# Start of the input projection: bank assignment for the x transposes, early splitting of the first weight slices, and early accumulation for row tiles 0 to 3

A Trainium2 kernel in raw Bass, reviewed for correctness before it was run.

## The reference

~~~python
import math
import jax, jax.numpy as jnp
from jax import lax
import numpy as np
D_MODEL = 1024
BATCH = 1
SEQ = 1024
DEPTH = 1
MIX_WIDTH = D_MODEL
ATT_WIDTH = MIX_WIDTH // 2
SGU_WIDTH = MIX_WIDTH - ATT_WIDTH
DIFF_HEADS = 4
DIFF_HEAD_DIM = ATT_WIDTH // DIFF_HEADS // 2
DIFF_VALUE_DIM = 2 * DIFF_HEAD_DIM
ROPE_DIM = DIFF_HEAD_DIM // 4
ROPE_THETA = 500000.0
QBLOCK = 128
SGU_GROUPS = 4
SGU_GROUP_WIDTH = SGU_WIDTH // SGU_GROUPS
CHUNK = 128
Q_COLS = DIFF_HEADS * 2 * DIFF_HEAD_DIM
K_COLS = DIFF_HEADS * 2 * DIFF_HEAD_DIM
V_COLS = DIFF_HEADS * DIFF_VALUE_DIM
IN_COLS = Q_COLS + K_COLS + V_COLS + 2 * SGU_WIDTH
N_GROUPS = 4
EXPERTS_PER_GROUP = 8
N_EXPERTS = N_GROUPS * EXPERTS_PER_GROUP
TOP_K_IN_GROUP = 2
D_FF_EXPERT = D_MODEL // 2
RMS_EPS = 1e-6
NEG_INF = -1e30
kernel_name = "hymba_diffattn_sgu_hmoe_layer"
def rms_norm(x, g):
    xf = x.astype(jnp.float32)
    y = xf * lax.rsqrt(jnp.mean(xf * xf, axis=-1, keepdims=True) + RMS_EPS)
    return (y * g.astype(jnp.float32)).astype(x.dtype)
def layer_norm(x, g, b):
    xf = x.astype(jnp.float32)
    mu = jnp.mean(xf, axis=-1, keepdims=True)
    xc = xf - mu
    y = xc * lax.rsqrt(jnp.mean(xc * xc, axis=-1, keepdims=True) + RMS_EPS)
    return (y * g.astype(jnp.float32) + b.astype(jnp.float32)).astype(x.dtype)
def rope_tables(positions):
    inv_freq = ROPE_THETA ** (-jnp.arange(0, ROPE_DIM, 2, dtype=jnp.float32) / ROPE_DIM)
    ang = positions.astype(jnp.float32)[..., None] * inv_freq
    return jnp.cos(ang), jnp.sin(ang)
def apply_partial_rope(x, cos, sin):
    half = ROPE_DIM // 2
    c = cos[:, :, None, None, :]
    s = sin[:, :, None, None, :]
    x1 = x[..., :half].astype(jnp.float32)
    x2 = x[..., half:ROPE_DIM].astype(jnp.float32)
    r1 = (x1 * c - x2 * s).astype(x.dtype)
    r2 = (x1 * s + x2 * c).astype(x.dtype)
    return jnp.concatenate([r1, r2, x[..., ROPE_DIM:]], axis=-1)
def diff_attention(q, k, v, lam):
    B, S, H, _, d = q.shape
    nb = S // QBLOCK
    kt = k.transpose(0, 2, 3, 1, 4)
    vt = v.transpose(0, 2, 1, 3)
    qb = q.transpose(0, 2, 3, 1, 4).reshape(B, H, 2, nb, QBLOCK, d).transpose(3, 0, 1, 2, 4, 5)
    key_pos = jnp.arange(S)
    def block(args):
        q_blk, i = args
        s = jnp.einsum('bhmqd,bhmkd->bhmqk', q_blk, kt, preferred_element_type=jnp.float32)
        q_pos = i * QBLOCK + jnp.arange(QBLOCK)
        mask = key_pos[None, :] <= q_pos[:, None]
        s = jnp.where(mask, s, NEG_INF)
        p = jax.nn.softmax(s, axis=-1)
        a = p[:, :, 0] - lam * p[:, :, 1]
        return jnp.einsum('bhqk,bhkv->bhqv', a.astype(vt.dtype), vt)
    out = lax.map(block, (qb, jnp.arange(nb)))
    return out.transpose(1, 0, 3, 2, 4).reshape(B, S, H, DIFF_VALUE_DIM)
def spatial_gating(u, v, ln_g, ln_b, w_s, b_s):
    B, S, _ = v.shape
    nc = S // CHUNK
    vn = layer_norm(v, ln_g, ln_b)
    vc = vn.reshape(B, nc, CHUNK, SGU_GROUPS, SGU_GROUP_WIDTH)
    w = w_s * jnp.tril(jnp.ones((CHUNK, CHUNK), dtype=w_s.dtype))
    s = jnp.einsum('gts,bcsgd->bctgd', w, vc) + b_s.T[None, None, :, :, None]
    return u * s.reshape(B, S, SGU_WIDTH)
def hier_moe(h, wg, bg, we, be, w_gate, w_up, w_down):
    B, S, D = h.shape
    T = B * S
    xt = h.reshape(T, D)
    g_logits = (xt @ wg).astype(jnp.float32) + bg.astype(jnp.float32)
    g_probs = jax.nn.softmax(g_logits, axis=-1)
    p_grp, grp = lax.top_k(g_probs, 1)
    e_logits = ((xt @ we).astype(jnp.float32) + be.astype(jnp.float32)).reshape(T, N_GROUPS, EXPERTS_PER_GROUP)
    e_logits = jnp.take_along_axis(e_logits, grp[:, :, None], axis=1)[:, 0]
    top_logit, top_e = lax.top_k(e_logits, TOP_K_IN_GROUP)
    gates = p_grp * jax.nn.softmax(top_logit, axis=-1)
    flat_id = (grp * EXPERTS_PER_GROUP + top_e).reshape(-1)
    order = jnp.argsort(flat_id)
    tok = order // TOP_K_IN_GROUP
    xs = xt[tok]
    sizes = jnp.bincount(flat_id, length=N_EXPERTS).astype(jnp.int32)
    hg = lax.ragged_dot(xs, w_gate, sizes)
    hu = lax.ragged_dot(xs, w_up, sizes)
    ys = lax.ragged_dot(jax.nn.silu(hg) * hu, w_down, sizes)
    ys = ys * gates.reshape(-1)[order][:, None].astype(ys.dtype)
    out = jnp.zeros((T, D), dtype=ys.dtype).at[tok].add(ys)
    return out.reshape(B, S, D)
def setup_inputs(seed: int = 0) -> dict:
    key = jax.random.key(seed)
    ks = jax.random.split(key, 24)
    f32 = jnp.float32
    L = DEPTH
    def nrm(k, shape, scale):
        return jax.random.normal(k, shape, f32) * scale
    x = jax.random.normal(ks[0], (BATCH, SEQ, D_MODEL), f32)
    offset = jax.random.randint(ks[1], (BATCH, 1), 0, 4096, dtype=jnp.int32)
    positions = (offset + jnp.arange(SEQ, dtype=jnp.int32)[None, :]).astype(jnp.int32)
    return {
        "x": x,
        "positions": positions,
        "norm_mix_g": 1.0 + nrm(ks[2], (L, D_MODEL), 0.02),
        "w_in": nrm(ks[3], (L, D_MODEL, IN_COLS), D_MODEL ** -0.5),
        "q_norm_g": 1.0 + nrm(ks[4], (L, DIFF_HEAD_DIM), 0.02),
        "k_norm_g": 1.0 + nrm(ks[5], (L, DIFF_HEAD_DIM), 0.02),
        "lambda_q1": nrm(ks[6], (L, DIFF_HEAD_DIM), 0.1),
        "lambda_k1": nrm(ks[7], (L, DIFF_HEAD_DIM), 0.1),
        "lambda_q2": nrm(ks[8], (L, DIFF_HEAD_DIM), 0.1),
        "lambda_k2": nrm(ks[9], (L, DIFF_HEAD_DIM), 0.1),
        "diff_out_norm_g": 1.0 + nrm(ks[10], (L, DIFF_VALUE_DIM), 0.02),
        "sgu_ln_g": 1.0 + nrm(ks[11], (L, SGU_WIDTH), 0.02),
        "sgu_ln_b": nrm(ks[12], (L, SGU_WIDTH), 0.02),
        "sgu_w": nrm(ks[13], (L, SGU_GROUPS, CHUNK, CHUNK), 0.5 * CHUNK ** -0.5),
        "sgu_b": 1.0 + nrm(ks[14], (L, SGU_GROUPS, CHUNK), 0.01),
        "sgu_out_norm_g": 1.0 + nrm(ks[15], (L, SGU_GROUPS, SGU_GROUP_WIDTH), 0.02),
        "w_out": nrm(ks[16], (L, MIX_WIDTH, D_MODEL), MIX_WIDTH ** -0.5),
        "norm_ffn_g": 1.0 + nrm(ks[17], (L, D_MODEL), 0.02),
        "router_group_w": nrm(ks[18], (L, D_MODEL, N_GROUPS), D_MODEL ** -0.5),
        "router_group_b": nrm(ks[19], (L, N_GROUPS), 0.01),
        "router_expert_w": nrm(ks[20], (L, D_MODEL, N_EXPERTS), D_MODEL ** -0.5),
        "router_expert_b": nrm(ks[21], (L, N_EXPERTS), 0.01),
        "expert_w_gate": nrm(ks[22], (L, N_EXPERTS, D_MODEL, D_FF_EXPERT), D_MODEL ** -0.5),
        "expert_w_up": nrm(jax.random.fold_in(ks[22], 1), (L, N_EXPERTS, D_MODEL, D_FF_EXPERT), D_MODEL ** -0.5),
        "expert_w_down": nrm(ks[23], (L, N_EXPERTS, D_FF_EXPERT, D_MODEL), D_FF_EXPERT ** -0.5),
    }
def reference(x, positions, norm_mix_g, w_in, q_norm_g, k_norm_g, lambda_q1, lambda_k1,
              lambda_q2, lambda_k2, diff_out_norm_g, sgu_ln_g, sgu_ln_b, sgu_w, sgu_b,
              sgu_out_norm_g, w_out, norm_ffn_g, router_group_w, router_group_b,
              router_expert_w, router_expert_b, expert_w_gate, expert_w_up, expert_w_down):
    B, S, _ = x.shape
    cos, sin = rope_tables(positions)
    scale = DIFF_HEAD_DIM ** -0.5
    h = x
    for l in range(DEPTH):
        lambda_init = 0.8 - 0.6 * math.exp(-0.3 * l)
        hn = rms_norm(h, norm_mix_g[l])
        proj = hn @ w_in[l]
        q, k, v, su, sv = jnp.split(
            proj, [Q_COLS, Q_COLS + K_COLS, Q_COLS + K_COLS + V_COLS, Q_COLS + K_COLS + V_COLS + SGU_WIDTH], axis=-1)
        q = q.reshape(B, S, DIFF_HEADS, 2, DIFF_HEAD_DIM)
        k = k.reshape(B, S, DIFF_HEADS, 2, DIFF_HEAD_DIM)
        v = v.reshape(B, S, DIFF_HEADS, DIFF_VALUE_DIM)
        q = apply_partial_rope(rms_norm(q, q_norm_g[l]), cos, sin) * scale
        k = apply_partial_rope(rms_norm(k, k_norm_g[l]), cos, sin)
        lam = (jnp.exp(jnp.sum(lambda_q1[l].astype(jnp.float32) * lambda_k1[l].astype(jnp.float32)))
               - jnp.exp(jnp.sum(lambda_q2[l].astype(jnp.float32) * lambda_k2[l].astype(jnp.float32)))
               + lambda_init)
        att = diff_attention(q, k, v, lam)
        att = rms_norm(att, diff_out_norm_g[l]) * (1.0 - lambda_init)
        att = att.reshape(B, S, ATT_WIDTH)
        su = jax.nn.gelu(su, approximate=False)
        sv = jax.nn.gelu(sv, approximate=False)
        sg = spatial_gating(su, sv, sgu_ln_g[l], sgu_ln_b[l], sgu_w[l], sgu_b[l])
        sg = rms_norm(sg.reshape(B, S, SGU_GROUPS, SGU_GROUP_WIDTH), sgu_out_norm_g[l]).reshape(B, S, SGU_WIDTH)
        mix = jnp.concatenate([att, sg], axis=-1)
        h = h + mix @ w_out[l]
        hn = rms_norm(h, norm_ffn_g[l])
        h = h + hier_moe(hn, router_group_w[l], router_group_b[l], router_expert_w[l], router_expert_b[l],
                         expert_w_gate[l], expert_w_up[l], expert_w_down[l])
    return h
_drawn_inputs = setup_inputs
def setup_inputs(seed=0):
    import zlib
    import numpy as np
    out = dict(_drawn_inputs(seed))
    spreads = {}
    factors = {'q_norm_g': 3.97,
     'k_norm_g': 3.273,
     'lambda_q1': 3.238,
     'lambda_k2': 6.891,
     'diff_out_norm_g': 10.377,
     'sgu_ln_g': 113.301,
     'sgu_ln_b': 145.698,
     'sgu_b': 200.0,
     'sgu_out_norm_g': 9.292,
     'router_group_b': 25.046,
     'router_expert_b': 24.66,
     'norm_ffn_g': 5.072}
    for name, (base, spread) in spreads.items():
        noise = np.random.default_rng([zlib.crc32(name.encode()), seed]).standard_normal(out[name].shape)
        drawn = base * np.exp(spread * noise) if base else spread * noise
        out[name] = __import__('jax').numpy.asarray(drawn.astype(out[name].dtype))
    for name, factor in factors.items():
        out[name] = (out[name] * factor).astype(out[name].dtype)
    return out
~~~

## The kernel before

This version passed the check below.

Parts that the change does not touch are left out, as marked.

~~~python
from contextlib import ExitStack
import numpy as np
import concourse.bass as bass
from concourse import mybir
ALU = mybir.AluOpType
ACT = mybir.ActivationFunctionType
AX = mybir.AxisListType
F32 = mybir.dt.float32
F32R = mybir.dt.float32r
BF16 = mybir.dt.bfloat16
I32 = mybir.dt.int32
P = 128
BANK = 512
KB = 1024
D = 1024
SEQ = 1024
T = SEQ // P
KD = D // P
H = 4
DH = 64
QK = 2 * H
ROPE = DH // 4
HALF = ROPE // 2
THETA = 500000.0
G = 4
WB = 512
NB_IN = 5
EPS = 1e-6
LAMBDA_INIT = 0.2
NEG = -1e30
NG, EG = 4, 8
NE = NG * EG
F = 512
OVER = 2 * SEQ // P - 1
NT = NE + OVER + 2
NTHR = SEQ // P - 1
ROUNDS = ((0, 2), (2, 6), (6, OVER))
EMPTY = 1 << 20
SV, SU, Q, K, V = range(5)
COLUMN = {Q: 0, K: 1, V: 2, SU: 3, SV: 4}
STEPS = NB_IN * KD
CHUNKS = 6
AHEAD = 5
CHUNK = 3 * D * F // CHUNKS // P
PROBS = 3
RAW, RING = 8, 4
def build(nc, x, positions, norm_mix_g, w_in, q_norm_g, k_norm_g, lambda_q1, lambda_k1, lambda_q2,
          lambda_k2, diff_out_norm_g, sgu_ln_g, sgu_ln_b, sgu_w, sgu_b, sgu_out_norm_g, w_out,
          norm_ffn_g, router_group_w, router_group_b, router_expert_w, router_expert_b,
          expert_w_gate, expert_w_up, expert_w_down, out):
    ctx = ExitStack()
    with ctx:
        hn2_dram = nc.dram_tensor("hn2_rows", [SEQ, D], F32).ap()
        y_dram = nc.dram_tensor("expert_rows", [2 * SEQ, D], F32).ap()
        base = -(-nc.sbuf_base // 64) * 64
        A = base + 31 * KB
        B = A + 64 * KB
        C = B + 80 * KB
        at_const = [base]
        def place(name, shape, dt, offset):
            return nc.alloc_sbuf_tensor_at(name, shape, dt, offset=offset)
        def const(name, shape, dt):
            size = int(np.prod(shape[1:])) * (2 if dt == BF16 else 4)
            t = place(name, shape, dt, at_const[0])
            at_const[0] += -(-size // 32) * 32
            assert at_const[0] <= A, name
            return t
        ident = const("ident", [P, P], F32)
        identb = const("identb", [P, P], BF16)
        causal = const("causal", [P, P], BF16)
        earlier = const("earlier", [P, P], BF16)
        onesb = const("onesb", [P, P], BF16)
        at_gmix = at_const[0]
        gmix = const("gmix", [P, D], F32)
        gffn = const("gffn", [P, D], F32)
        at_ln = at_const[0]
        lng = const("lng", [P, WB], F32)
        lnb = const("lnb", [P, WB], F32)
        gsgu = const("gsgu", [P, WB], F32)
        gatt = const("gatt", [P, P], F32)
        gq = const("gq", [P, DH], F32)
# ... lines 82 to 109 left out
        mixc = const("mixc", [P, H * T], F32)
        hn_hi = place("hn_hi", [P, KD, SEQ], F32R, A)
        hn_lo = place("hn_lo", [P, KD, SEQ], F32R, A + 32 * KB)
        qT = place("qT", [P, H, SEQ], F32, A)
        kT = place("kT", [P, H, SEQ], F32, A + 16 * KB)
# ... lines 115 to 127 left out
        xin = place("xin", [P, T, D], F32, B + 40 * KB)
        xs = place("xs", [P, 2, D], F32, B + 16 * KB)
        sq1 = place("sq1", [P, D], F32, B + 24 * KB)
        wsm = place("wsm", [P, G, P], F32, B + 32 * KB)
# ... lines 132 to 134 left out
        mix_lo = [place(f"mix_lo{i}", [P, KD, P], F32R, B + (16 * (1 - i) + 4) * KB) for i in range(2)]
        w_raw = place("w_raw", [P, RAW, WB], F32, C)
        w_hi = place("w_hi", [P, RING, WB], F32R, C + 16 * KB)
        w_lo = place("w_lo", [P, RING, WB], F32R, C + 24 * KB)
        wo_raw = place("wo_raw", [P, KD, D], F32, C)
        wo_lo = place("wo_lo", [P, KD, D], F32R, C)
        wo_hi = [place(f"wo_hi{kk}", [P, D], F32R, at + 4 * KB * (kk % n)) for kk, (at, n) in
                 enumerate(4 * [(A + 48 * KB, 4)] + 2 * [(B + 24 * KB, 2)] + 2 * [(B + 56 * KB, 2)])]
        ew_raw = place("ew_raw", [P, CHUNKS, CHUNK], F32, B)
# ... lines 144 to 152 left out
        R = A + 38 * KB
        at_r = [R]
        def scratch(name, shape, dt=F32):
            size = int(np.prod(shape[1:])) * (2 if dt == BF16 else 4)
            t = place(name, shape, dt, at_r[0])
            at_r[0] += -(-size // 32) * 32
            assert at_r[0] <= A + 48 * KB, name
            return t
        r8 = {n: scratch(n, [P, T]) for n in ("gmax", "gsum", "pgrp", "grank", "m1", "r1", "m2", "r2", "dm", "e2",
                                                "den", "gate1", "gate2")}
# ... lines 163 to 198 left out
        PS = [ctx.enter_context(nc.psum_tensor(f"ps{i}", [P, 2 * BANK], F32)) for i in range(4)]
# ... lines 200 to 205 left out
        def sem(name):
            return ctx.enter_context(nc.semaphore(name))
# ... lines 208 to 258 left out
        SMALL = [(lng[:, :], sgu_ln_g.broadcast_to([P, WB])), (lnb[:, :], sgu_ln_b.broadcast_to([P, WB])),
# ... lines 260 to 289 left out
        def _(sp):
# ... lines 291 to 293 left out
            for s in range(STEPS):
# ... lines 295 to 297 left out
                if s >= RAW:
                    sp.wait_ge(w_lo_done, s - RAW + 1)
                sp.dma_start(w_raw[:, s % RAW, :], w_slice(s)).then_inc(w_in_sem[s % RAW], 16)
            sp.wait_ge(w_used, STEPS)
            sp.dma_start(wo_raw[:, :, :], w_out[0].rearrange("(k p) n -> p k n", p=P)).then_inc(wo_in, 16)
            sp.wait_ge(s_ready, 2 * H * T)
# ... lines 304 to 331 left out
        def _(pool):
            steps = [0]
            def link(ins):
                steps[0] += 1
                ins.then_inc(pool_step, 1)
                pool.wait_ge(pool_step, steps[0])
            pool.memset(onesb[:, :], 1.0).then_inc(made, 1)
# ... lines 339 to 372 left out
            def rotate(n):
# ... lines 374 to 384 left out
                pool.wait_ge(pool_step, steps[0])
                pool.tensor_tensor(x1, rp[:, 0], rp[:, 1], ALU.subtract).then_inc(qk_done, 1)
                pool.tensor_tensor(x2, rp[:, 2], rp[:, 3], ALU.add).then_inc(qk_done, 1)
            pool.wait_ge(sin_done, 2)
# ... lines 389 to 395 left out
            rotate(2 * T - 1)
            for kk in range(KD):
                pool.wait_ge(wo_hi_done, kk + 1)
                pool.tensor_tensor(wo_lo[:, kk, :], wo_raw[:, kk, :], wo_hi[kk][:, :].bitcast(F32), ALU.subtract)\
                    .then_inc(wo_lo_done, 1)
            for i, (m, t) in enumerate(normed):
# ... lines 402 to 407 left out
                if m is su:
                    pool.tensor_tensor(su[:, t, :], su[:, t, :], gsgu[:, :], ALU.mult).then_inc(sg_done, 1)
                else:
                    pool.tensor_tensor(mt, mt, gatt[:, :].unsqueeze(1).broadcast_to([P, H, P]), ALU.mult)\
                        .then_inc(att_done, 1)
# ... lines 413 to 428 left out
            for c in range(AHEAD):
                pool.wait_ge(ew_hi_done, c + 1)
                pool.tensor_tensor(ew_lo[:, c, :], ew_raw[:, c, :], ew_hi[:, c, :].bitcast(F32), ALU.subtract)\
                    .then_inc(ew_lo_done, 1)
            pool.wait_ge(slots_ready, 1)
            last_token, last_row = pool.to_reg(SEQ - 1), pool.to_reg(2 * SEQ - 1)
            def fetch_rows(i, is_set, times):
# ... lines 436 to 439 left out
                pool.indirect_dma_start(
                    out=xg[:, :], out_offset=None, in_=hn2_dram,
                    in_offset=bass.IndirectOffsetOnAxis(ap=idx1[:, 0:1], axis=0),
                    bounds_check=last_token, oob_is_err=False).then_inc(rows_in, 16)
            def tile(n):
                pool.wait_ge(rows_turned, n + 1)
# ... lines 446 to 451 left out
                pool.indirect_dma_start(
                    out=y_dram, out_offset=bass.IndirectOffsetOnAxis(ap=idx2[:, 0:1], axis=0),
                    in_=y[:, :], in_offset=None,
                    bounds_check=last_row, oob_is_err=False).then_inc(y_out, 16)
                pool.wait_ge(rows_in, 16 * n + 32)
                pool.wait_ge(y_out, 16 * n)
            fetch_rows(0, idx_first, 1)
            pool.wait_ge(rows_turned, 1)
            pool.wait_ge(rows_in, 16)
            fetch_rows(1, idx_first, 2)
            pool.wait_ge(rows_in, 32)
            with pool.Fori(1, NE + 1) as n:
                tile(n)
            pool.wait_ge(eid_ready, 2)
            more_tiles(pool, tile, NE + 1)
            pool.memset(idx2[:, :], 0).then_inc(moe_done, 1)
        @block.scalar
        def _(act):
            def copy(dst, src):
                return nc.scalar.activation(dst, src, ACT.Copy)
            def square_x(t):
                act.wait_ge(x_in[t], 16)
                if t:
                    act.wait_ge(ss_ready, t)
                nc.scalar.activation(sq1[:, :], xin[:, t, :], ACT.Square,
                                     accum_out=ss[:, t:t + 1]).then_inc(ss_ready, 1)
            def split_w(s):
                act.wait_ge(w_in_sem[s % RAW], 16 * (s // RAW + 1))
                if s >= RING:
                    act.wait_ge(w_used, s - RING + 1)
                copy(w_hi[:, s % RING, :], w_raw[:, s % RAW, :]).then_inc(w_hi_done, 1)
            for t in range(3):
                square_x(t)
            for t in range(T):
                if t + 3 < T:
                    square_x(t + 3)
                act.wait_ge(x_turned, t + 1)
                copy(hn_hi[:, :, P * t:P * t + P], PS[t % 2][:, :].rearrange("p (k n) -> p k n", n=P))\
                    .then_inc(hn_hi_done, 1)
            for s in range(RING):
                split_w(s)
            act.wait_ge(rope_arg, 2)
            nc.scalar.activation(sn[:, :, :], ang[:, 2], ACT.Sin).then_inc(sin_done, 1)
            nc.scalar.activation(cs[:, :, :], ang[:, 3], ACT.Sin).then_inc(sin_done, 1)
            act.wait_ge(lam_dot, 1)
            nc.scalar.activation(lam[:, 2:4], lam[:, 0:2], ACT.Exp).then_inc(lam_exp, 1)
            def evacuate(j):
                for t in range(T):
                    if t < T - 1:
                        act.wait_ge(acc_ready, (T - 1) * j + t + 1)
                    else:
                        act.wait_ge(w_used, KD * (j + 1))
                    dst = {SV: sv, SU: su, Q: q, K: k, V: v}[j]
                    nc.scalar.activation(dst[:, t, :], bank(t), ACT.Gelu if j in (SV, SU) else ACT.Copy)\
                        .then_inc(acc_out, 1)
            for s in range(STEPS):
                if s % KD == KD - 1:
                    evacuate(s // KD)
                if s + RING < STEPS:
                    split_w(s + RING)
            for t in range(T):
                act.wait_ge(qk_turned, 2 * t + 1)
                copy(qT[:, :, P * t:P * t + P], q_bank(t).rearrange("p (h n) -> p h n", n=P)).then_inc(qT_done, 1)
            def exponentials(u, m):
                n = u // H + 1
                act.wait_ge(max_done, 2 * u + m + 1)
                if u >= PROBS:
                    act.wait_ge(a_turned, done_groups(u - PROBS))
                nc.scalar.activation(prob[:, u % PROBS, m, 0:P * n], PS[(2 * u + m) % 3][:, 0:P * n], ACT.Exp,
                                     bias=nmax[:, 2 * u + m:2 * u + m + 1],
                                     accum_out=lsum[:, u, m:m + 1]).then_inc(exp_done, 1)
            def turned_out(u, group):
                w = min(4, u // H + 1 - 4 * group)
                act.wait_ge(a_turned, done_groups(u - 1) + group + 1)
                if u >= 2:
                    act.wait_ge(o_ready, u - 1)
                copy(probT[:, u % 2, 4 * group:4 * group + w, :],
                     bank(6)[:, 0:P * w].rearrange("p (k n) -> p k n", n=P)).then_inc(aT_done, 1)
            def sum_squares(i):
                m, t = normed[i]
                if m is su:
                    act.wait_ge(sg_gated, 2 * G if t >= T // 2 else G)
                else:
                    act.wait_ge(o_done, H * (t + 1))
                act.wait_ge(inv_done, max(2 * T, 2 * T + i - 1))
# ... lines 537 to 539 left out
            def upper_mixed(t):
                act.wait_ge(mix_turned, t + 1)
                copy(mix_hi[t % 2][:, :, :], PS[0][:, :].rearrange("p (k n) -> p k n", n=P))\
                    .then_inc(mix_hi_done, 1)
            act.wait_ge(wo_in, 16)
            exponentials(0, 0)
            exponentials(0, 1)
            for u in range(H * T):
                if u + 1 < H * T:
                    exponentials(u + 1, 0)
                else:
                    upper_mixed(0)
                turned_out(u, 0)
# ... lines 553 to 556 left out
                if u < KD:
                    copy(wo_hi[u][:, :], wo_raw[:, u, :]).then_inc(wo_hi_done, 1)
                if u in norm_at:
                    sum_squares(list(norm_at).index(u))
# ... lines 561 to 567 left out
            def norm_out(t):
# ... lines 569 to 571 left out
                if t:
                    act.wait_ge(logits, t)
                copy(hnT2[:, :, :], PS[1][:, :].rearrange("p (k n) -> p k n", n=P)).then_inc(hT_done, 1)
            for t in range(T + 1):
                if t:
# ... lines 577 to 581 left out
            def split_chunks(i, chunks):
                for c in chunks:
                    act.wait_ge(ew_in[c], 16 * i + 16)
                    copy(ew_hi[:, c, :], ew_raw[:, c, :]).then_inc(ew_hi_done, 1)
            def turn_rows(i):
                act.wait_ge(rows_turned, i + 1)
                copy(xT_hi[:, :, :], PS[1][:, :].rearrange("p (k n) -> p k n", n=P)).then_inc(xT_hi_done, 1)
            def tile(i, ahead):
                act.wait_ge(chunk_used, CHUNKS * i + 2)
                nc.scalar.activation(gact[:, :], bank(0), ACT.Silu).then_inc(silu_done, 1)
                split_chunks(i, range(AHEAD, CHUNKS))
                act.wait_ge(hid_turned, i + 1)
                copy(actT_hi[:, :, :], bank(4).rearrange("p (k n) -> p k n", n=P)).then_inc(actT_hi_done, 1)
                turn_rows(i + 1)
                if ahead:
                    split_chunks(i + 1, range(AHEAD - 1))
                act.wait_ge(chunk_used, CHUNKS * i + CHUNKS)
                act.wait_ge(idx2_set, i + 1)
                copy(y[:, 0:BANK], bank(6)).then_inc(ya_done, 1)
                if ahead:
                    split_chunks(i + 1, range(AHEAD - 1, AHEAD))
# ... lines 603 to 608 left out
            turn_rows(0)
            with act.Fori(0, NE - 1) as i:
                tile(i, True)
            tile(NE - 1, False)
            act.wait_ge(eid_ready, 2)
            def one_more(o):
                split_chunks(o + NE, range(AHEAD))
                tile(o + NE, False)
            more_tiles(act, one_more)
        @block.vector
        def _(dve):
            steps = [0]
            def link(ins):
                steps[0] += 1
                ins.then_inc(dve_step, 1)
                dve.wait_ge(dve_step, steps[0])
            def residual(t, b):
                if b == 0:
                    dve.wait_ge(hx_in[t], 16)
                dve.wait_ge(mixed, 2 * t + b + 1)
                dst = h[:, t, BANK * b:BANK * b + BANK]
                dve.tensor_tensor(dst, bank(4 + b), dst, ALU.add).then_inc(h_ready, 1)
            def take_logits(t):
                dve.wait_ge(logits, t + 1)
                dve.tensor_tensor(lg[:, t, :], bank(6 + t % 2)[:, 0:NG + NE], rbias[:, :], ALU.add).then_inc(lg_done, 1)
            dve.wait_ge(gmix_in, 16)
            def scale_x(t):
                dve.wait_ge(rs_ready, t + 1)
                if t >= 2:
                    dve.wait_ge(x_turned, t - 1)
                dve.scalar_tensor_tensor(out=xs[:, t % 2, :], in0=xin[:, t, :], scalar=rs[:, t:t + 1],
                                         in1=gmix[:, :], op0=ALU.mult, op1=ALU.mult).then_inc(xs_ready, 1)
            def lower(dst, turned, hi, t):
                return dve.tensor_tensor(dst[:, :, P * t:P * t + P],
                                         turned.rearrange("p (k n) -> p k n", n=P),
                                         hi[:, :, P * t:P * t + P].bitcast(F32), ALU.subtract)
            scale_x(0)
            for t in range(T):
                if t + 1 < T:
                    scale_x(t + 1)
                dve.wait_ge(hn_hi_done, t + 1)
                lower(hn_lo, PS[t % 2][:, :], hn_hi, t).then_inc(hn_lo_done, 1)
            def split_w(s):
                dve.wait_ge(w_hi_done, s + 1)
                dve.tensor_tensor(w_lo[:, s % RING, :], w_raw[:, s % RAW, :], w_hi[:, s % RING, :].bitcast(F32),
                                  ALU.subtract).then_inc(w_lo_done, 1)
            for s in range(RING):
                split_w(s)
            dve.wait_ge(small_in, 16 * len(SMALL))
            link(dve.tensor_copy(posf[:, :], posi[:, :]))
            for i in range(HALF):
                link(dve.tensor_scalar(ang[:, 0, :, i], posf[:, :], float(np.float32(THETA ** (-2.0 * i / ROPE))), None,
                                       ALU.mult))
            a0, turns, a2, a3 = (ang[:, i] for i in range(4))
            ROUND = 1.5 * 2.0 ** 23
            T1, T2 = 6.28125, 0.001934051513671875
            T3 = 2 * np.pi - T1 - T2
            link(dve.tensor_scalar(turns, a0, 1 / (2 * np.pi), None, ALU.mult))
            link(dve.tensor_scalar(turns, turns, ROUND, None, ALU.add))
            link(dve.tensor_scalar(turns, turns, ROUND, None, ALU.subtract))
            for c in (T1, T2, float(np.float32(T3))):
                link(dve.scalar_tensor_tensor(out=a0, in0=turns, scalar=-c, in1=a0, op0=ALU.mult, op1=ALU.add))
            LIM = 3.1415925
            dve.tensor_scalar(a2, a0, LIM, -LIM, ALU.min, ALU.max).then_inc(rope_arg, 1)
            link(dve.tensor_scalar(turns, a0, np.pi / 2, None, ALU.is_gt))
            link(dve.tensor_scalar(a3, a0, np.pi / 2, None, ALU.add))
            link(dve.scalar_tensor_tensor(out=a3, in0=turns, scalar=-2 * np.pi, in1=a3, op0=ALU.mult, op1=ALU.add))
            dve.tensor_scalar(a3, a3, LIM, -LIM, ALU.min, ALU.max).then_inc(rope_arg, 1)
            link(dve.tensor_tensor(lam4[:, 0:2, :], lam4[:, 0:2, :], lam4[:, 2:4, :], ALU.mult))
            dve.reduce_sum(lam[:, 0:2], lam4[:, 0:2, :], AX.X).then_inc(lam_dot, 1)
            dve.wait_ge(lam_exp, 1)
            link(dve.tensor_tensor(lam[:, 4:5], lam[:, 3:4], lam[:, 2:3], ALU.subtract))
            link(dve.tensor_scalar(lam[:, 5:6], lam[:, 4:5], -LAMBDA_INIT, None, ALU.add))
            dve.wait_ge(ws_turned, 1)
            dve.tensor_copy(wsT[:, :, :], bank(7).rearrange("p (g n) -> p g n", n=P)).then_inc(ws_out, 1)
            def layer_norm(t):
                dve.wait_ge(acc_out, T * SV + t + 1)
                if t:
                    dve.wait_ge(mv_ready, t)
                link(dve.bn_stats(stat[:, :], sv[:, t, :]))
                dve.bn_aggr(mv[:, t, :], stat[:, :]).then_inc(mv_ready, 1)
            def item(n):
                return (q, k)[n // T][:, n % T, :].rearrange("p (g d) -> p g d", d=DH)
            def norm_sums(n):
                dve.wait_ge(acc_out, T * Q + n + 1)
                if n >= 2:
                    dve.wait_ge(inv_done, n - 1)
# ... lines 696 to 706 left out
            dve.wait_ge(consts_done, 2)
            for s in range(STEPS):
                j, t = s // KD, s % KD
                if s + RING < STEPS:
                    split_w(s + RING)
                if j == SV + 1:
                    layer_norm(t)
# ... lines 714 to 730 left out
            def maximum(u, m):
                n = u // H + 1
                dve.wait_ge(s_ready, 2 * u + m + 1)
                dve.tensor_reduce(nmax[:, 2 * u + m:2 * u + m + 1], PS[(2 * u + m) % 3][:, 0:P * n], AX.X, ALU.max,
                                  negate=True).then_inc(max_done, 1)
            def combine(u):
# ... lines 737 to 749 left out
            def lower_mixed(t):
                dve.wait_ge(mix_hi_done, t + 1)
                dve.tensor_tensor(mix_lo[t % 2][:, :, :], PS[0][:, :].rearrange("p (k n) -> p k n", n=P),
                                  mix_hi[t % 2][:, :, :].bitcast(F32), ALU.subtract).then_inc(mix_lo_done, 1)
            maximum(0, 0)
            maximum(0, 1)
# ... lines 756 to 793 left out
            link(dve.tensor_reduce(R8["gmax"], lg[:, :, 0:NG], AX.X, ALU.max))
            dve.tensor_tensor(gd[:, :, :], lg[:, :, 0:NG], over(R8["gmax"], gs), ALU.subtract).then_inc(gd_ready, 1)
            dve.wait_ge(gd_ready, 1)
            link(dve.scalar_tensor_tensor(out=grk[:, :, :], in0=gd[:, :, :], scalar=0.0,
# ... lines 798 to 814 left out
            dve.tensor_tensor(cnt[:, :, :], oh1[:, :, :], oh2[:, :, :], ALU.add).then_inc(cnt_ready, 1)
            dve.tensor_tensor(R8["dm"], R8["m2"], R8["m1"], ALU.subtract).then_inc(dm_ready, 1)
            dve.wait_ge(counted, 1)
            link(dve.tensor_copy(total[:, :], bank(7)[:, 0:NE]))
# ... lines 819 to 828 left out
            all_over = before
            link(dve.tensor_tensor(offs[:, :], all_over, nover[:, :], ALU.subtract))
            link(dve.tensor_tensor(offs[:, :], offs[:, :], ecol, ALU.subtract))
            link(dve.tensor_scalar(offs[:, :], offs[:, :], float(NE - 1), float(P), ALU.add, ALU.mult))
            pos = bank(6)[:, 0:T * NE].rearrange("p (t e) -> p t e", e=NE)
# ... lines 834 to 879 left out
            def split_chunks(i, chunks):
                for c in chunks:
                    dve.wait_ge(ew_hi_done, CHUNKS * i + c + 1)
                    dve.tensor_tensor(ew_lo[:, c, :], ew_raw[:, c, :], ew_hi[:, c, :].bitcast(F32), ALU.subtract)\
                        .then_inc(ew_lo_done, 1)
            def turn_rows(i):
                dve.wait_ge(xT_hi_done, i + 1)
                dve.tensor_tensor(xT_lo[:, :, :], PS[1][:, :].rearrange("p (k n) -> p k n", n=P),
                                  xT_hi[:, :, :].bitcast(F32), ALU.subtract).then_inc(xT_lo_done, 1)
            def tile(i, ahead):
                split_chunks(i, range(AHEAD, CHUNKS))
                dve.wait_ge(chunk_used, CHUNKS * i + 4)
                dve.wait_ge(silu_done, i + 1)
                dve.tensor_tensor(hid[:, :], bank(1), gact[:, :], ALU.mult).then_inc(hid_done, 1)
                dve.wait_ge(actT_hi_done, i + 1)
                dve.tensor_tensor(actT_lo[:, :, :], bank(4).rearrange("p (k n) -> p k n", n=P),
                                  actT_hi[:, :, :].bitcast(F32), ALU.subtract).then_inc(actT_lo_done, 1)
                turn_rows(i + 1)
                if ahead:
                    split_chunks(i + 1, range(AHEAD - 1))
                dve.wait_ge(chunk_used, CHUNKS * i + CHUNKS)
                dve.wait_ge(idx2_set, i + 1)
                dve.tensor_copy(y[:, BANK:], bank(7)).then_inc(yb_done, 1)
                if ahead:
                    split_chunks(i + 1, range(AHEAD - 1, AHEAD))
            turn_rows(0)
            with dve.Fori(0, NE - 1) as i:
                tile(i, True)
            tile(NE - 1, False)
            def one_more(o):
                split_chunks(o + NE, range(AHEAD))
                tile(o + NE, False)
            more_tiles(dve, one_more)
            for t in range(T):
                dve.wait_ge(yin_sem[t], 16)
                dve.scalar_tensor_tensor(out=h[:, t, :], in0=yin[:, t, 0, :], scalar=r8["gate1"][:, t:t + 1],
                                         in1=h[:, t, :], op0=ALU.mult, op1=ALU.add).then_inc(h1_done, 1)
                dve.wait_ge(h1_done, t + 1)
                dve.scalar_tensor_tensor(out=h[:, t, :], in0=yin[:, t, 1, :], scalar=r8["gate2"][:, t:t + 1],
                                         in1=h[:, t, :], op0=ALU.mult, op1=ALU.add).then_inc(h2_done, 1)
        @block.tensor
        def _(pe):
            pe.wait_ge(made, 5)
            def turn(dst, src, n=KD):
                for b in range(n):
                    ins = pe.transpose(dst[:, P * b:P * b + P], src[:, P * b:P * b + P], ident[:, :])
                return ins
            for t in range(T):
                pe.wait_ge(xs_ready, t + 1)
                if t >= 2:
                    pe.wait_ge(hn_lo_done, t - 1)
                turn(PS[t % 2][:, :], xs[:, t % 2, :]).then_inc(x_turned, 1)
            pe.wait_ge(ws_masked, 1)
            for g in range(G):
                ins = pe.transpose(bank(7)[:, P * g:P * g + P], wsm[:, g, :], ident[:, :])
            ins.then_inc(ws_turned, 1)
            pe.wait_ge(hn_lo_done, T)
            def project(s, hi, lo):
                j, kk = s // KD, s % KD
                pe.wait_ge(w_lo_done, s + 1)
                for t in range(T):
                    if kk == 0 and j:
                        pe.wait_ge(acc_out, T * (j - 1) + t + 1)
                    if s == 0 and t == 7:
                        pe.wait_ge(ws_out, 1)
                    rows = slice(P * t, P * t + P)
                    w = w_hi[:, s % RING, :]
                    pe.matmul(bank(t), lo[:, kk, rows], w, start=(kk == 0), stop=False)
                    pe.matmul(bank(t), hi[:, kk, rows], w_lo[:, s % RING, :], start=False, stop=False)
                    ins = pe.matmul(bank(t), hi[:, kk, rows], w, start=False, stop=(kk == KD - 1))
                    if kk == KD - 1 and t < T - 1:
                        ins.then_inc(acc_ready, 1)
                ins.then_inc(w_used, 1)
            for s in range(STEPS):
                project(s, hn_hi, hn_lo)
            pe.wait_ge(sv_done, T)
            for i in range(2 * G):
                c0, g = T // 2 * (i // G), i % G
                if i < 6:
                    pe.wait_ge(acc_out, T * (NB_IN - 1) + i + 1)
                else:
                    pe.wait_ge(sg_gated, i - 5)
                pe.matmul(bank(i % 6).rearrange("p (c d) -> p c d", d=P), wsT[:, g, :],
                          sv[:, c0:c0 + T // 2, P * g:P * g + P], start=True, stop=True).then_inc(sg_ready, 1)
            pe.wait_ge(acc_out, NB_IN * T)
            for t in range(T):
                pe.wait_ge(qk_done, 2 * (T + t + 1))
                if t == 1:
                    pe.wait_ge(sg_gated, 6)
                if t >= 2:
                    pe.wait_ge(qT_done, t - 1)
                    pe.wait_ge(kT_done, t - 1)
                turn(q_bank(t), q[:, t, :], H).then_inc(qk_turned, 1)
                turn(k_bank(t), k[:, t, :], H).then_inc(qk_turned, 1)
            pe.wait_ge(qT_done, T)
            pe.wait_ge(kT_done, T)
            pe.wait_ge(sg_gated, 2 * G)
            def scores(u, m):
                t, hd, w = u // H, u % H, 2 * u + m
                n = P * (t + 1)
                if w >= 3:
                    pe.wait_ge(exp_done, w - 2)
                half = slice(DH * m, DH * m + DH)
                for c0 in range(0, n, BANK):
                    c1 = min(n, c0 + BANK)
                    pe.matmul(PS[w % 3][:, c0:c1], qT[half, hd, P * t:P * t + P], kT[half, hd, c0:c1],
                              start=True, stop=(c1 < n))
                pe.matmul(PS[w % 3][:, n - P:n], identb[:, :], causal[:, :], start=False, stop=True)\
                    .then_inc(s_ready, 1)
            def turn_weights(u, group):
                pe.wait_ge(a_ready, u + 1)
                before = done_groups(u - 1) + group
                if before:
                    pe.wait_ge(aT_done, before)
                turn(bank(6), prob[:, u % PROBS, 0, BANK * group:], min(4, u // H + 1 - 4 * group))\
                    .then_inc(a_turned, 1)
            def values(u):
# ... lines 997 to 1000 left out
                for b in range(n):
                    ins = pe.matmul(bank(7)[:, 0:P], probT[:, u % 2, b, :], v[:, b, P * hd:P * hd + P],
                                    start=(b == 0), stop=(b == n - 1))
                ins.then_inc(o_ready, 1)
            def product(dst, hi, lo, w_hi, w_lo, first, last):
                pe.matmul(dst, hi, w_hi, start=first, stop=False)
                pe.matmul(dst, hi, w_lo, start=False, stop=False)
                return pe.matmul(dst, lo, w_hi, start=False, stop=last)
            def turn_mixed(t):
                pe.wait_ge(att_done, t + 1)
                pe.wait_ge(sg_done, t + 1)
                if t:
                    pe.wait_ge(mix_lo_done, t)
                turn(PS[0][:, 0:BANK], att[:, t, :], H)
                turn(PS[0][:, BANK:], su[:, t, :], G).then_inc(mix_turned, 1)
            def project_out(t, b):
                pe.wait_ge(mix_lo_done, t + 1)
                if t:
                    pe.wait_ge(h_ready, 2 * t - 1 + b)
                cols = slice(BANK * b, BANK * b + BANK)
                for kk in range(KD):
                    ins = product(bank(4 + b), mix_hi[t % 2][:, kk, :], mix_lo[t % 2][:, kk, :], wo_hi[kk][:, cols],
                                  wo_lo[:, kk, cols], kk == 0, kk == KD - 1)
                ins.then_inc(mixed, 1)
            for u in range(2):
                for m in range(2):
# ... lines 1027 to 1041 left out
            def turn_normed(t):
                pe.wait_ge(hn2_ready, t + 1)
                if t:
                    pe.wait_ge(hT_done, t)
                turn(PS[1][:, :], hn2[:, t % 2, :]).then_inc(h_turned, 1)
            def router_logits(t):
                pe.wait_ge(hT_done, t + 1)
# ... lines 1049 to 1052 left out
                for b in range(KD):
                    ins = pe.matmul(bank(6 + t % 2)[:, 0:NG + NE], hnT2[:, b, :], router[:, b, :],
                                    start=(b == 0), stop=(b == KD - 1))
                ins.then_inc(logits, 1)
            for t in range(T + 1):
                if t + 1 < T:
# ... lines 1059 to 1068 left out
            flat = cnt[:, :, :].rearrange("p t e -> p (t e)")
            pe.matmul(bank(6)[:, 0:T * NE], earlier[:, :], flat, start=True, stop=False)
            for t in range(T):
                if t + 1 < T:
                    later = [P, T - 1 - t, NE]
                    pe.matmul(bank(6)[:, NE * (t + 1):NE * T].rearrange("p (t e) -> p t e", e=NE), onesb[:, :],
                              cnt[:, t:t + 1, :].broadcast_to(later), start=False, stop=(t == T - 2))
                ins = pe.matmul(bank(7)[:, 0:NE], onesb[:, :], cnt[:, t, :], start=(t == 0), stop=(t == T - 1))
            ins.then_inc(counted, 1)
            pe.wait_ge(hot_ready, 3)
            for ct in range(2 * T):
                ins = pe.matmul(bank(5)[:, 0:2 * NT], hot_row[:, ct, :],
                                entries[:, ct, :, :].rearrange("p v n -> p (v n)"), start=(ct == 0),
                                stop=(ct == 2 * T - 1))
            ins.then_inc(table_ready, 1)
            def turn_rows(i, part):
                if part == 0:
# ... lines 1086 to 1088 left out
                if part:
                    ins.then_inc(rows_turned, 1)
            def tile(i):
                pe.wait_ge(xT_lo_done, i + 1)
                for side in range(2):
                    for kk in range(KD):
# ... lines 1095 to 1099 left out
                        if row == KD // 2 - 1:
                            ins.then_inc(chunk_used, 1)
                turn_rows(i + 1, 0)
                pe.wait_ge(hid_done, i + 1)
                turn(bank(4), hid[:, :], F // P).then_inc(hid_turned, 1)
                turn_rows(i + 1, 1)
                pe.wait_ge(actT_hi_done, i + 1)
# ... lines 1107 to 1116 left out
                for kk in range(F // P):
# ... lines 1118 to 1121 left out
                    if kk % 2:
                        ins.then_inc(chunk_used, 1)
            pe.wait_ge(lg_done, T)
            pe.wait_ge(slots_ready, 1)
# ... lines 1126 to 1131 left out
_INS = ["x", "positions", "norm_mix_g", "w_in", "q_norm_g", "k_norm_g", "lambda_q1", "lambda_k1", "lambda_q2",
# ... lines 1133 to 1135 left out
def kernel(**inputs):
# ... lines 1137 to 1142 left out
    for name in _INS:
        a = _np.ascontiguousarray(inputs[name])
        arrays[f"in_{name}"] = a
        args.append(nc.dram_tensor(f"in_{name}", a.shape, _mybir.dt.from_np(a.dtype), kind="ExternalInput").ap())
    args.append(nc.dram_tensor("out_0", (1, SEQ, D), F32, kind="ExternalOutput").ap())
# ... lines 1148 to 1151 left out
~~~

## The change

The change keeps the tensor engine busy while x is still being normalised, transposed and split. The x transposes move to the upper half of PSUM (`PS[2 + t % 2]`). The first four weight slices are split during iterations 3 and 4 of the x loop. From iteration 4 on, each transpose is followed by the first four contraction steps for row tile `t - EARLY`, accumulated in banks 0 to 3. The main loop then does only row tiles 4 to 7 for those four steps and continues as before.

~~~diff
--- before.py
+++ after.py
@@ -41,8 +41,9 @@
 STEPS = NB_IN * KD
 CHUNKS = 6
 AHEAD = 5
 CHUNK = 3 * D * F // CHUNKS // P
+EARLY = 4
 PROBS = 3
 RAW, RING = 8, 4
 def build(nc, x, positions, norm_mix_g, w_in, q_norm_g, k_norm_g, lambda_q1, lambda_k1, lambda_q2,
           lambda_k2, diff_out_norm_g, sgu_ln_g, sgu_ln_b, sgu_w, sgu_b, sgu_out_norm_g, w_out,
@@ -485,12 +486,13 @@
             for t in range(T):
                 if t + 3 < T:
                     square_x(t + 3)
                 act.wait_ge(x_turned, t + 1)
-                copy(hn_hi[:, :, P * t:P * t + P], PS[t % 2][:, :].rearrange("p (k n) -> p k n", n=P))\
+                copy(hn_hi[:, :, P * t:P * t + P], PS[2 + t % 2][:, :].rearrange("p (k n) -> p k n", n=P))\
                     .then_inc(hn_hi_done, 1)
-            for s in range(RING):
-                split_w(s)
+                if EARLY - 1 <= t <= EARLY:
+                    for s in range(RING // 2):
+                        split_w(RING // 2 * (t - EARLY + 1) + s)
             act.wait_ge(rope_arg, 2)
             nc.scalar.activation(sn[:, :, :], ang[:, 2], ACT.Sin).then_inc(sin_done, 1)
             nc.scalar.activation(cs[:, :, :], ang[:, 3], ACT.Sin).then_inc(sin_done, 1)
             act.wait_ge(lam_dot, 1)
@@ -641,20 +643,21 @@
             def lower(dst, turned, hi, t):
                 return dve.tensor_tensor(dst[:, :, P * t:P * t + P],
                                          turned.rearrange("p (k n) -> p k n", n=P),
                                          hi[:, :, P * t:P * t + P].bitcast(F32), ALU.subtract)
-            scale_x(0)
-            for t in range(T):
-                if t + 1 < T:
-                    scale_x(t + 1)
-                dve.wait_ge(hn_hi_done, t + 1)
-                lower(hn_lo, PS[t % 2][:, :], hn_hi, t).then_inc(hn_lo_done, 1)
             def split_w(s):
                 dve.wait_ge(w_hi_done, s + 1)
                 dve.tensor_tensor(w_lo[:, s % RING, :], w_raw[:, s % RAW, :], w_hi[:, s % RING, :].bitcast(F32),
                                   ALU.subtract).then_inc(w_lo_done, 1)
-            for s in range(RING):
-                split_w(s)
+            scale_x(0)
+            for t in range(T):
+                if t + 1 < T:
+                    scale_x(t + 1)
+                dve.wait_ge(hn_hi_done, t + 1)
+                lower(hn_lo, PS[2 + t % 2][:, :], hn_hi, t).then_inc(hn_lo_done, 1)
+                if EARLY - 1 <= t <= EARLY:
+                    for s in range(RING // 2):
+                        split_w(RING // 2 * (t - EARLY + 1) + s)
             dve.wait_ge(small_in, 16 * len(SMALL))
             link(dve.tensor_copy(posf[:, :], posi[:, :]))
             for i in range(HALF):
                 link(dve.tensor_scalar(ang[:, 0, :, i], posf[:, :], float(np.float32(THETA ** (-2.0 * i / ROPE))), None,
@@ -923,36 +926,40 @@
             def turn(dst, src, n=KD):
                 for b in range(n):
                     ins = pe.transpose(dst[:, P * b:P * b + P], src[:, P * b:P * b + P], ident[:, :])
                 return ins
+            def project(s, t):
+                j, kk = s // KD, s % KD
+                if kk == 0 and j:
+                    pe.wait_ge(acc_out, T * (j - 1) + t + 1)
+                rows = slice(P * t, P * t + P)
+                w = w_hi[:, s % RING, :]
+                pe.matmul(bank(t), hn_lo[:, kk, rows], w, start=(kk == 0), stop=False)
+                pe.matmul(bank(t), hn_hi[:, kk, rows], w_lo[:, s % RING, :], start=False, stop=False)
+                return pe.matmul(bank(t), hn_hi[:, kk, rows], w, start=False, stop=(kk == KD - 1))
             for t in range(T):
                 pe.wait_ge(xs_ready, t + 1)
                 if t >= 2:
                     pe.wait_ge(hn_lo_done, t - 1)
-                turn(PS[t % 2][:, :], xs[:, t % 2, :]).then_inc(x_turned, 1)
+                turn(PS[2 + t % 2][:, :], xs[:, t % 2, :]).then_inc(x_turned, 1)
+                if t >= EARLY:
+                    for s in range(RING):
+                        pe.wait_ge(w_lo_done, s + 1)
+                        project(s, t - EARLY)
             pe.wait_ge(ws_masked, 1)
+            pe.wait_ge(hn_lo_done, T)
             for g in range(G):
                 ins = pe.transpose(bank(7)[:, P * g:P * g + P], wsm[:, g, :], ident[:, :])
             ins.then_inc(ws_turned, 1)
-            pe.wait_ge(hn_lo_done, T)
-            def project(s, hi, lo):
-                j, kk = s // KD, s % KD
+            for s in range(STEPS):
                 pe.wait_ge(w_lo_done, s + 1)
-                for t in range(T):
-                    if kk == 0 and j:
-                        pe.wait_ge(acc_out, T * (j - 1) + t + 1)
+                for t in range(EARLY if s < RING else 0, T):
                     if s == 0 and t == 7:
                         pe.wait_ge(ws_out, 1)
-                    rows = slice(P * t, P * t + P)
-                    w = w_hi[:, s % RING, :]
-                    pe.matmul(bank(t), lo[:, kk, rows], w, start=(kk == 0), stop=False)
-                    pe.matmul(bank(t), hi[:, kk, rows], w_lo[:, s % RING, :], start=False, stop=False)
-                    ins = pe.matmul(bank(t), hi[:, kk, rows], w, start=False, stop=(kk == KD - 1))
-                    if kk == KD - 1 and t < T - 1:
+                    ins = project(s, t)
+                    if s % KD == KD - 1 and t < T - 1:
                         ins.then_inc(acc_ready, 1)
                 ins.then_inc(w_used, 1)
-            for s in range(STEPS):
-                project(s, hn_hi, hn_lo)
             pe.wait_ge(sv_done, T)
             for i in range(2 * G):
                 c0, g = T // 2 * (i // G), i % G
                 if i < 6:
~~~

## The check

The check is the build for the chip, then a run in the instruction-level simulator with its race detector on. The run must end, and the outputs must be finite and agree with the reference within bounds. The ways it can end:

A. it passes
B. a data race: two accesses to the same memory (SBUF, PSUM or DRAM) that nothing orders, a PSUM bank conflict among them
C. a semaphore race: a wait that different increments can meet, or an increment or clear that is not ordered with a wait and can change what the wait sees
D. deadlock or hang: instructions wait on each other for ever, whether the build finds the cycle, the simulator stops, or the run times out
E. NaN or inf turns up in an output or on the way
F. wrong values: finite, but they differ from the reference by more than the check allows
G. a read of memory that was never written or still holds another tile's data, or an access out of bounds
H. the build refuses the kernel: no space, an operand or instruction that the hardware rules do not allow, or a check of the builder such as low-precision accumulation
I. the chip stops the program with an error

## The review, before the run

**PSUM banks.** `scores` uses `PS[w % 3]` beside `bank(6)` and `bank(7)`, so `bank(t)` is half of `PS[t // 2]`. The x transposes now write banks 4 to 7. Early projection writes `bank(t - EARLY)`, which is banks 0 to 3, so they are disjoint.
- ACT and DVE read only `PS[2 + t % 2]` in this phase; both readers were changed along with the writer.
- Reuse of a transpose pair is held by `pe.wait_ge(hn_lo_done, t - 1)`. DVE's `lower` follows `hn_hi_done`, so that wait covers ACT's read as well.

**Bank 7.** It holds half of x tile 7, then the `wsm` transposes, then accumulator 7. The wait `pe.wait_ge(hn_lo_done, T)` now stands before the `wsm` transposes, which is needed because tile 7 sits in `PS[3]`. Accumulator 7 still waits for `ws_out` at `s == 0 and t == 7`, and `range(EARLY, T)` contains 7. Banks 4 to 6 are free once `hn_lo_done` is 8.

**Operands of the early matmuls.** At `t = 4` PE has seen `hn_lo_done >= 3` and needs tile 0. At `t = 7` it has seen 6 and needs tile 3. `hn_hi` is ordered through the same chain.
- ACT and DVE still write later column tiles of `hn_hi` and `hn_lo` meanwhile. Those columns are disjoint but interleaved by stride.
- The earlier version already let ACT write tile `t + 1` of `hn_hi` while DVE read tile `t`, and it passed. A detector that mistakes interleaving for overlap is therefore unlikely.

**Weight ring.** `RING // 2 * (t - EARLY + 1) + s` gives 0, 1 at `t = 3` and 2, 3 at `t = 4`, on both ACT and DVE. All four slots are first uses.
- `w_used` is still incremented once per step in the main loop. That is after the early reads on the same in-order engine, so slot reuse at `s >= RING` is safe.
- `w_hi`, `w_lo` and `w_raw` lie from C to C + 32 KB. The x-stage buffers `xin`, `xs`, `sq1` and `wsm` lie in B, and `hn_hi` and `hn_lo` in A. Splitting earlier overwrites none of them.

**Deadlock.** The tightest place is PE at `t = 4`, waiting for `w_lo_done >= 4` before it transposes tile 5.
- DVE at `t = 4` runs `scale_x(5)`, which needs `x_turned >= 4`; it is 5, because the turn is issued before the wait. It then needs `hn_hi_done >= 5`.
- ACT at `t = 4` runs `square_x(7)`, sees `x_turned >= 5`, copies tile 4 and splits slices 2 and 3.
- None of these needs tile 5 transposed. `rs_ready >= 6` needs `square_x(5)`, issued by ACT at `t = 2`.
- The first eight weight loads wait on no `w_lo_done`. SP lines 295 to 297 are not shown; a wait there on the end of the x stage, before slices 0 to 3, could close a cycle.

**Counts.** For `s < 4`, row tiles 0 to 3 run early and 4 to 7 run later, so each pair runs once. `acc_ready` is incremented only at `s % KD == KD - 1`, never early: seven per block, as `evacuate` expects. `w_used` reaches `STEPS`. Repeated waits on `w_lo_done` only ask for values already reached, and DVE alone increments it here.

**Accumulation and numerics.** Each bank gets `start` once, at `kk == 0` on the `hn_lo` product, and then every step in order. Open groups are in separate banks, so no start clears another group, as the Trainium skill's PSUM page requires. Sums are formed in the same order as before.

**Aliases over x buffers.** `sv` is written after `acc_ready` at `s = 7`, still behind `hn_lo_done >= T`. Shapes and dtypes are unchanged.

The place that deserves the least trust is the wait by PE at `t = 4` for slices 2 and 3, in combination with the hidden SP lines.

Chances: A 93%, B 2%, C 1%, D 2%, E 0.3%, F 0.7%, G 0.5%, H 0.4%, I 0.1%.

Forecast: A.

## The result

The version passed the check.

## An earlier try

An earlier version of this change deadlocked:

~~~text
DeadlockException: Deadlock detected!
simulate(): machine quiescent with 41 timeline(s) still parked — deadlock:
  core 0 I-1553: parked on SemWait { wait: SyncWait { sync_type: semaphore, id: 139, ant_name: Some("x_turned"), wait_mode: sem_ge_imm, wait_value: Some(6), wait_reg: None }, receive_overhead_ns: 8 }
  core 0 I-1555: parked on DeviceAcquire { device: Engine { engine: Activation, component: WAIT_STAGE }, role: OTHER, parts: DeviceParts { mask: 65535, mode: 0 } }
  core 0 I-1557: parked on DeviceAcquire { device: Engine { engine: Activation, component: WAIT_STAGE }, role: OTHER, parts: DeviceParts { mask: 65535, mode: 0 } }
  core 0 I-1559: parked on DeviceAcquire { device: Engine { engine: Activation, component: WAIT_STAGE }, role: OTHER, parts: DeviceParts { mask: 65535, mode: 0 } }
  core 0 I-1561: parked on DeviceAcquire { device: Engine { engine: Activation, component: WAIT_STAGE }, role: OTHER, parts: DeviceParts { mask: 65535, mode: 0 } }
  core 0 I-1563: parked on DeviceAcquire { device: Engine { engine: Activation, component: WAIT_STAGE }, role: OTHER, parts: DeviceParts { mask: 65535, mode: 0 } }
[cut]
~~~

From that version to this one:

~~~diff
--- before.py
+++ after.py
@@ -483,20 +483,21 @@
                 copy(w_hi[:, s % RING, :], w_raw[:, s % RAW, :]).then_inc(w_hi_done, 1)
             for t in range(3):
                 square_x(t)
             for t in range(T):
                 if t + 3 < T:
                     square_x(t + 3)
                 act.wait_ge(x_turned, t + 1)
                 copy(hn_hi[:, :, P * t:P * t + P], PS[2 + t % 2][:, :].rearrange("p (k n) -> p k n", n=P))\
                     .then_inc(hn_hi_done, 1)
-                if 0 <= t - EARLY + 1 < RING:
-                    split_w(t - EARLY + 1)
+                if EARLY - 1 <= t <= EARLY:
+                    for s in range(RING // 2):
+                        split_w(RING // 2 * (t - EARLY + 1) + s)
             act.wait_ge(rope_arg, 2)
             nc.scalar.activation(sn[:, :, :], ang[:, 2], ACT.Sin).then_inc(sin_done, 1)
             nc.scalar.activation(cs[:, :, :], ang[:, 3], ACT.Sin).then_inc(sin_done, 1)
             act.wait_ge(lam_dot, 1)
             nc.scalar.activation(lam[:, 2:4], lam[:, 0:2], ACT.Exp).then_inc(lam_exp, 1)
             def evacuate(j):
                 for t in range(T):
                     if t < T - 1:
                         act.wait_ge(acc_ready, (T - 1) * j + t + 1)
@@ -647,20 +648,21 @@
                 dve.wait_ge(w_hi_done, s + 1)
                 dve.tensor_tensor(w_lo[:, s % RING, :], w_raw[:, s % RAW, :], w_hi[:, s % RING, :].bitcast(F32),
                                   ALU.subtract).then_inc(w_lo_done, 1)
             scale_x(0)
             for t in range(T):
                 if t + 1 < T:
                     scale_x(t + 1)
                 dve.wait_ge(hn_hi_done, t + 1)
                 lower(hn_lo, PS[2 + t % 2][:, :], hn_hi, t).then_inc(hn_lo_done, 1)
-                if 0 <= t - EARLY + 1 < RING:
-                    split_w(t - EARLY + 1)
+                if EARLY - 1 <= t <= EARLY:
+                    for s in range(RING // 2):
+                        split_w(RING // 2 * (t - EARLY + 1) + s)
             dve.wait_ge(small_in, 16 * len(SMALL))
             link(dve.tensor_copy(posf[:, :], posi[:, :]))
             for i in range(HALF):
                 link(dve.tensor_scalar(ang[:, 0, :, i], posf[:, :], float(np.float32(THETA ** (-2.0 * i / ROPE))), None,
                                        ALU.mult))
             a0, turns, a2, a3 = (ang[:, i] for i in range(4))
             ROUND = 1.5 * 2.0 ** 23
             T1, T2 = 6.28125, 0.001934051513671875
             T3 = 2 * np.pi - T1 - T2
~~~

## Which parts matter

Each of these was run through the same check:

- the change without its part at lines 650 to 656 (from `lower(hn_lo, PS[t % 2][:, :], hn_hi, t).then_inc(hn_lo_done, 1)`) of the kernel before: read memory that it had not written, or went out of bounds ("RuntimeError: Attempt to read data for psum tensor ps0 (id: 1) accessed memory that's uninitialized")
- the change without its part at lines 931 to 954 (from `turn(PS[t % 2][:, :], xs[:, t % 2, :]).then_inc(x_turned, 1)`) of the kernel before: read memory that it had not written, or went out of bounds ("RuntimeError: Attempt to read data for psum tensor ps2 (id: 3) accessed memory that's uninitialized")

## Why

**Splits placed before they are needed.** PE at trip `t = 4` turns tile 4, then runs `pe.wait_ge(w_lo_done, s + 1)` for all four slices, and only then reaches trip 5, which turns tile 5. Everything that produces `w_lo_done >= 4` must therefore come before any ACT or DVE wait for tile 5.

In the passing version `if EARLY - 1 <= t <= EARLY:` splits slices 0 and 1 at trip 3, and slices 2 and 3 at trip 4. ACT at trip 4 needs `x_turned >= 5`, which PE gives before its weight waits. DVE at trip 4 needs `x_turned >= 4` for `scale_x(5)`, then `hn_hi_done >= 5`. No such wait needs tile 5 turned.

The earlier try shows what a small slip does. Its `if 0 <= t - EARLY + 1 < RING:` split one slice per trip, at trips 3 to 6.
- In ACT's order, `act.wait_ge(x_turned, t + 1)` of trip 5, for 6, stands before the split of slice 2.
- In PE's order, the wait for slice 2 (`w_lo_done >= 3`) stands before the turn of tile 5, which gives the sixth `x_turned`.

ACT waited for PE's tile 5, and PE waited for slice 2. DVE could not help, because its lower half needs ACT's `w_hi_done`.

The report shows a wait on `x_turned` for value 6, with later instructions parked on the Activation wait stage. PE's own wait is not among the printed lines; it follows from the code. The diff from that try changes only where ACT and DVE split, so the placement decides.

**Transposes and their readers move together.** Early accumulators are banks 0 to 3, so the turns, ACT's copy and DVE's `lower` all use `PS[2 + t % 2]`.
- Without DVE's part, `lower` read `ps0`, which nothing had written.
- Without PE's part, a reader of the new pair found `ps2` unwritten; ACT's copy is the first such read in the code.
- ACT's part alone left out was not run.

**Bank 7.** Tile 7 lies in `PS[3]`, banks 6 and 7. `pe.wait_ge(hn_lo_done, T)` now precedes the `wsm` transposes into `bank(7)`. In its old place, those transposes could have overwritten tile 7 while ACT or DVE still read it; not run. Accumulator 7 still waits for `ws_out`, since `range(EARLY, T)` includes 7.

**Early operands.** The trip that projects tile `t - EARLY` has already waited for `hn_lo_done >= t - 1`. At trip 4 that is 3, and tile 0 needs 1; at trip 7 it is 6, and tile 3 needs 4.

**Ring and counts.** `w_used` still rises once per step of the main loop, after the early reads on the same engine. Slots are refilled only behind `act.wait_ge(w_used, s - RING + 1)`. For the first four steps, tiles 0 to 3 run early and tiles 4 to 7 in the main loop, so each product is added once. `acc_ready` stays at seven per block. Incrementing `w_used` in the early loop would have freed slots before tiles 4 to 7 read them; not run.

**Accumulation.** Each of the eight banks holds one group at a time, started once per block at `kk == 0`, with steps in order. No start clears another group.

The evidence does not settle whether the change saves time. It also does not test the moved `hn_lo_done` wait on its own.

## On a chip

No run on a chip is shown, so the time saved is open, as are the chip's own results. By the code, concurrent engines work in different PSUM banks in this phase, and the Trainium skill's PSUM page (PSUM bank collisions) reports such pairs clean in its measurements.

## The review in hindsight

The forecast was right. The deciding step was to take PE's wait at `t = 4` and list what ACT and DVE need up to that trip, ending in "None of these needs tile 5 transposed." The earlier try failed at exactly this place, where slice 2 was split one trip too late. The review also named it as the place of least trust.

The bank check matches the runs with a part left out: "both readers were changed along with the writer" is the condition that each of those runs broke. The review also saw that the moved `hn_lo_done` wait is needed for bank 7.

Its one open point was SP's lines left out of the listing. The pass shows that they close no cycle. No real flaw stands out.

## What to carry to other kernels

When work is pulled forward into a loop shared by several engines, find the first trip in which one engine waits for all of the new input, and check that every producer finishes it without a result that this engine gives only after that wait. Spreading the production over trips 3 to 6, two trips too many, deadlocked here. When a PSUM buffer moves, change its writer and every reader together, and recheck what next uses the banks it now occupies.
